# A change to a kernel

A Trainium2 kernel in Tile. Each change is traced through the code before it is run; then its result is given, and at the end why.

## The inputs

From the reference program:

~~~python
D_MODEL = 1024
BATCH = 1
SEQ = 256
DEPTH = 2
GRID_W = 64
CTX_LEN = 256
Q_BLOCK = 128
ROPE_BASE = 10000.0
EPS = 1e-6
MLA_HEADS = 8
MLA_NOPE = 64
MLA_ROPE = 32
MLA_QK = MLA_NOPE + MLA_ROPE
MLA_V = 64
MLA_Q_RANK = 384
MLA_KV_RANK = 256
GQA_HEADS = 8
GQA_KV_HEADS = 2
GQA_GROUP = GQA_HEADS // GQA_KV_HEADS
GQA_DIM = 64
FOUR_GROUPS = 4
FOUR_GROUP_DIM = 128
FOUR_WIDTH = FOUR_GROUPS * FOUR_GROUP_DIM
D_FF = 2816
CONV_W = 3
N_BRANCH = 3
KV_COLS = MLA_KV_RANK + MLA_ROPE + 2 * GQA_KV_HEADS * GQA_DIM
Q_COLS = MLA_Q_RANK + GQA_HEADS * GQA_DIM
FOUR_START = KV_COLS + Q_COLS
GATE_START = FOUR_START + FOUR_WIDTH
IN_COLS = GATE_START + N_BRANCH * D_MODEL
A_HEADS = 8
A_HEAD_DIM = 64
A_WIDTH = A_HEADS * A_HEAD_DIM
DILATED_PATTERNS = ((128, 1), (512, 4), (2048, 16))
A_HALF_STEPS = 64
A_BLOCK = 64
REL_BUCKETS = 32
REL_MAX_DISTANCE = 1024
B_HEADS = 4
B_KEY_DIM = 128
B_VAL_DIM = 256
B_K_WIDTH = B_HEADS * B_KEY_DIM
B_V_WIDTH = B_HEADS * B_VAL_DIM
CHUNK = 32
def setup_inputs(seed=0):
    out = dict(first_inputs(seed))
    for name, value in second_inputs(seed + 1).items():
        if name != "x":
            out[name + "_2"] = value
    return out
def setup_inputs(seed=0):
    import zlib
    import numpy as np
    out = dict(_drawn_inputs(seed))
    spreads = {}
    factors = {'ctx': 2.968,
     'b_mod': 3.808,
     'g_norm1': 8.0,
     'g_norm2': 6.056,
     'g_cq': 8.0,
     'g_ckv': 8.0,
     'g_qn_mla': 8.0,
     'g_kn_mla': 8.0,
     'g_qn_gqa': 8.0,
     'g_kn_gqa': 8.0,
     'conv_b': 8.0,
     'gla_gate_up_2': 2.674,
     'gla_gate_bias_2': 7.741,
     'gla_norm_2': 28.764,
     'hgrn_lower_bounds_2': 8.0,
     'hgrn_norm_2': 25.542,
     'rel_bias_2': 8.0}
    for name, (base, spread) in spreads.items():
        noise = np.random.default_rng([zlib.crc32(name.encode()), seed]).standard_normal(out[name].shape)
        drawn = base * np.exp(spread * noise) if base else spread * noise
        out[name] = __import__('jax').numpy.asarray(drawn.astype(out[name].dtype))
    for name, factor in factors.items():
        out[name] = (out[name] * factor).astype(out[name].dtype)
    return out
~~~

## The kernel

This version passes the check below. Parts that the changes do not touch are left out, as marked.

~~~python
import math
from contextlib import ExitStack
import numpy as np
import concourse.bass as bass
import concourse.tile as tile
from concourse import mybir
from concourse._compat import with_exitstack
F32 = mybir.dt.float32
F32R = mybir.dt.float32r
I32 = mybir.dt.int32
AF = mybir.ActivationFunctionType
ALU = mybir.AluOpType
# ... lines 13 to 15 left out
P = 128
D = 1024
KD = D // P
SEQ = 256
# ... lines 20 to 31 left out
def constants():
# ... lines 33 to 42 left out
    def rope(rot):
        n_f = rot // 4
        row = np.repeat(np.arange(SEQ // 64, dtype=np.float32), 64)
# ... lines 46 to 71 left out
    def __init__(self, nc, name, a, slack=0):
# ... lines 73 to 88 left out
        (a, b, _), (c, d, _) = (s.indices(n) for s, n in zip(ix, self.shape))
# ... lines 90 to 99 left out
def setup(nc, inputs):
    arrays, packs, A = {}, [], {}
    def put(name, a):
        a = np.ascontiguousarray(a)
        arrays[f"{name}_dram"] = a
        A[name] = nc.dram_tensor(f"{name}_dram", a.shape, mybir.dt.from_np(a.dtype), kind="ExternalInput").ap()
# ... lines 106 to 136 left out
def tile_kernel(ctx: ExitStack, tc: tile.TileContext, A, C, out):
    nc = tc.nc
    def pool(name, bufs=1, space=None, side=None, stack=ctx):
# ... lines 140 to 146 left out
        return stack.enter_context(tc.tile_pool(name=name, bufs=bufs, **kw))
# ... lines 148 to 155 left out
    last_ops = {}
    def psum(shape, tag="acc"):
        return ps.tile(shape, F32, tag=tag, name=tag, bufs=PBUFS[tag])
    BUFS = {"w": 8, "t": 20, "acc": 2, "wraw": 4, "wspl": 4}
    PBUFS = {"acc": 5, "tp": 2, "po": 1}
    def sc(shape, name, tag="w", bufs=None, dt=F32):
        return scr.tile(shape, dt, tag=tag, name=name, bufs=bufs or BUFS[tag])
# ... lines 163 to 172 left out
    RAW = 1024
    def wload(src):
        k, c = src.shape[0] // P, src.shape[1]
        raw = wp.tile([P, RAW], F32, tag="wraw", name="wraw", bufs=BUFS["wraw"])
        v = raw[:, : k * c].rearrange("p (k c) -> p k c", k=k)
        first = load_after.pop() if load_after else None
        with tc.issue_after(first.ins) if first else ExitStack():
            last_ops["load"] = nc.sync.dma_start(out=v, in_=src.part())
        return v
    load_after = []
    def wsplit(v, into=None):
        k, c = v.shape[1], v.shape[2]
        if into is not None:
            hi, lo = into if isinstance(into, list) else (into[:, 0], into[:, 1])
# ... lines 187 to 190 left out
        act, dve = held.pop() if held else (None, None)
        with tc.issue_after(act.ins) if act else ExitStack():
            nc.scalar.copy(out=w(hi), in_=v)
        with tc.issue_after(dve.ins) if dve else ExitStack():
# ... lines 195 to 197 left out
    def hold(n):
        held[:] = [(last_ops["act"], last_ops["dve"])] * n
    def mm3(o, lh, ll, rh, rl, first, last):
        nc.tensor.matmul(o, lh, rh, start=first, stop=False)
        nc.tensor.matmul(o, lh, rl, start=False, stop=False)
        last_ops["pe"] = nc.tensor.matmul(o, ll, rh, start=False, stop=last)
    def proj_fm_steps(w, c0, ncols, act, evict, T):
        ah, al = act
        K = w.shape[0] // P
        cr = min(512, RAW // K // P * P)
        cp = min(256, 1024 // K // P * P)
        for cb in range(0, ncols, cr):
            cw = min(cr, ncols - cb)
            raw = wload(w[:, c0 + cb : c0 + cb + cw])
            for pc in range(0, cw, cp):
                pw = min(cp, cw - pc)
                wh, wl = wsplit(raw[:, :, pc : pc + pw])
                for c in range(0, pw, P):
                    o = psum([P, 512])
                    for k in range(K):
                        mm3(o[:, :T], wh[:, k, c : c + P], wl[:, k, c : c + P], ah(k), al(k), k == 0, k == K - 1)
                    evict((cb + pc + c) // P, o[:, :T])
                    yield
    def proj_fm(*a):
        for _ in proj_fm_steps(*a):
            pass
    def fm_half(ws, act, os_, a, ks=range(KD), n=256):
        ah, al = act
        sl = slice(a, a + n)
        for o, (wh, wl) in zip(os_, ws):
            for k in ks:
                mm3(o[:, sl], wh[:, k], wl[:, k], ah(k)[:, sl], al(k)[:, sl], k == 0, k == KD - 1)
            yield
    def tm_half(ws, n, act, tts, evict, os_=None, k=0):
        ah, al = act
        os_ = os_ or [psum([P, 512]) for _ in tts]
        for wh, wl in ws:
# ... lines 235 to 239 left out
            yield
# ... lines 241 to 243 left out
    def halves_last(ws, act, evict):
        ah, al = act
        for a in (0, 256):
            ct = 0
            for wh, wl in ws():
                K, cp = wh.shape[1], wh.shape[2]
                for c in range(0, cp, P):
                    o = psum([P, 512])
# ... lines 252 to 256 left out
                    yield
    def chain(*gens):
        for g in gens:
            yield from g
    def beside(work, bg, skip=0):
        for i, _ in enumerate(work):
            if i >= skip:
                next(bg, None)
    def pipeline(units, fill=None, every=1):
        n = max(len(u) for u in units)
        for s in range(len(units) + n - 1):
# ... lines 268 to 270 left out
            if fill is not None and s % every == 0:
                next(fill, None)
    def proj_tm_steps(w, c0, widths, act, tts, evict):
        ah, al = act
        K = w.shape[0] // P
        for wi, n in enumerate(widths):
            os_ = [psum([P, 512]) for _ in tts]
            kr = min(KD, RAW // n)
            kp = min(4, 1024 // n)
            for k0 in range(0, K, kr):
                raw = wload(w[k0 * P : min(K, k0 + kr) * P, c0 : c0 + n])
                for k1 in range(0, raw.shape[1], kp):
                    kn = min(kp, raw.shape[1] - k1)
                    wh, wl = wsplit(raw[:, k1 : k1 + kn, :])
# ... lines 285 to 289 left out
                    if k0 + k1 + kn < K:
                        yield
# ... lines 292 to 294 left out
            yield
    def proj_tm(*a):
        for _ in proj_tm_steps(*a):
            pass
    def to_hilo(hi, lo, src):
        last_ops["act"] = nc.scalar.copy(out=hi, in_=src)
        last_ops["dve"] = nc.vector.tensor_tensor(out=lo, in0=src, in1=hi.bitcast(F32), op=ALU.subtract)
    def rsqrt_cols(ss, n, mul, eps, name):
# ... lines 303 to 305 left out
        last_ops["pow"] = nc.gpsimd.tensor_tensor(out=r[:, :n], in0=t[:, :n], in1=mhalf[:, :n], op=ALU.pow)
        return r[:, :n]
    def transposed(src_tiles, dst_evict, rows=P):
        o = psum([P, 512], tag="tp")
        for j, s in enumerate(src_tiles):
            last_ops["tp"] = nc.tensor.transpose(o[: s.shape[1], j * P : j * P + s.shape[0]], s, ident[: s.shape[0], : s.shape[0]])
        dst_evict(o)
# ... lines 313 to 326 left out
    pick = const1("pick", [P, 2, 32])
    nc.vector.memset(pick, 0.0)
    for v in range(2):
        nc.vector.memset(pick[:, v, v : v + 1], 1.0)
    par, rowbc = [], []
    for l in range(DEPTH):
        t = const1(f"par{l}", [P, 245])
        par.append(
            dict(bm=t[:, 0:48], g1=t[:, 48:56], g2=t[:, 56:64], gcq=t[:, 64:67], gckv=t[:, 67:69], cb=t[:, 69:113],
                 cw=t[:, 113:245].rearrange("p (j c) -> p j c", j=3), all=t)
        )
        rb = const1(f"rowbc{l}", [P, 320])
        rowbc.append(dict(qm=rb[:, 0:96], km=rb[:, 96:192], qg=rb[:, 192:256], kg=rb[:, 256:320], all=rb))
    def after(t, x):
        t = t.rearrange("p a b -> p (a b)") if len(t.shape) == 3 else t
        nc.vector.tensor_copy(out=t[:, 0:1], in_=x[: t.shape[0], 0:1])
    def load_par(l):
        small.dma_start(out=par[l]["all"], in_=A["par"][l])
        small.dma_start(out=rowbc[l]["all"], in_=A["rows"][l].partition_broadcast(P))
        for n, w in (("qm", 96), ("qg", 64)):
            nc.vector.tensor_scalar(out=rowbc[l][n], in0=rowbc[l][n], scalar1=w ** -0.5, scalar2=None, op0=ALU.mult)
    rope = const1("rope", [P, 2, 192])
    modT = [const1(f"mod{l}", [P, 48, 2]) for l in range(DEPTH)]
    class Mod:
# ... lines 351 to 357 stand in the diff
                if k == 0:
                    self.acc = [self.src.tile([P, 1024], F32, tag=f"macc{v}", name="macc", bufs=2) for v in vs]
                raw = self.src.tile([P, 2, 1024], F32, tag="mraw", name="mraw", bufs=self.bufs)
                nc.sync.dma_start(
                    out=raw, in_=A["w_mod"][l, k * P : (k + 2) * P, g * 1024 : (g + 1) * 1024].rearrange("(j p) c -> p j c", p=P)
                )
                for j in range(2):
                    for v in vs:
                        a, c = self.acc[v], cT[:, k + j, v : v + 1]
                        if k + j == 0:
                            p = nc.vector.tensor_scalar(out=a, in0=raw[:, j], scalar1=c, scalar2=None, op0=ALU.mult)
                        else:
# ... lines 370 to 390 stand in the diff
                    in0=o2[:, :256].rearrange("p (b j r) -> p b j r", b=2, j=4)[:, :, :, 0:2],
# ... lines 392 to 398 stand in the diff
            po_mod[:] = [psum([P, 512], tag="po")[:, :256]]
        (o,) = po_mod
        for k in ks:
            tag = ("whi", "wlo")[k % 2]
            raw = wp.tile([P, 1024], F32, tag=tag, name="mraw0", bufs=BUFS["wspl"])
            with tc.issue_after(last_ops["load"].ins) if "load" in last_ops else ExitStack():
                last_ops["load"] = nc.sync.dma_start(out=raw, in_=A["w_mod0"][h, k])
            for j in range(4):
                last_ops["pe"] = nc.tensor.matmul(
                    o[32 * j : 32 * j + 32, :], cT[:, k, :], raw[:, j * 256 : j * 256 + 256], start=(k == 0), stop=(k == KD - 1)
                )
        if ks[-1] < KD - 1:
            return
        t = sc([P, 512], "modrow")[:, :256]
        nc.scalar.copy(out=t, in_=o)
        def ev(o2):
# ... lines 415 to 419 left out
                    in1=par[0]["bm"][:, sl].rearrange("p (i b) -> p b i", i=2).unsqueeze(3).to_broadcast([P, 2, 2, 2]), op=ALU.add,
                )
        transposed([t[:, b * P : (b + 1) * P] for b in range(2)], ev)
    class Squares:
        def __init__(self, apart=True):
            self.acc = sc([P, 512], "nacc", tag="acc")
            self.last, self.apart = {}, apart
        def add(self, k, a, T):
            sl = slice(a, a + T)
            if k == 0:
                nc.scalar.activation(out=self.acc[:, sl], in_=X[k][:, sl], func=AF.Square)
                return
            sq = sc([P, 512], "nsq")
            nc.scalar.activation(out=sq[:, :T], in_=X[k][:, sl], func=AF.Square)
# ... lines 434 to 440 stand in the diff
                nc.tensor.matmul(o[:, i : i + 1], self.acc[:, t : t + P], ones[:, 0:1], start=True, stop=not self.apart)
                if self.apart:
                    last_ops["pe"] = nc.tensor.matmul(o[:, i : i + 1], self.last[t], ones[:, 0:1], start=False, stop=True)
    def norm_factor(acc, t0, t1, res, tag="acc", slack=0):
        nt = (t1 - t0) // P
        o = psum([P, 512], tag="po")
        acc.columns(o, t0, t1)
        r = rsqrt_cols(o[:, :nt], nt, 1.0 / D, EPS, "nr")
        dg = sc([P, 4, P], "ndiag")
        nc.vector.tensor_tensor(
            out=dg[:, :nt, :], in0=ident.unsqueeze(1).to_broadcast([P, nt, P]), in1=r.unsqueeze(2).to_broadcast([P, nt, P]), op=ALU.mult
        )
        for _ in range(1 + slack):
            yield
        rb = psum([P, 512], tag=tag)
        with tc.issue_after(last_ops["pe"].ins) if "pe" in last_ops else ExitStack():
# ... lines 457 to 463 stand in the diff
        w = 1 if a == 0 else 0
# ... lines 465 to 471 stand in the diff
        nc.vector.scalar_tensor_tensor(
            out=ab[:, kk], in0=modT[l][:, s0 + KD : s0 + 2 * KD, w][:, kk], scalar=1.0, in1=g[:, kk], op0=ALU.add, op1=ALU.mult
        )
        for k in ks:
            A_, B_ = ab[:, k : k + 1], modT[l][:, s0 + k, w : w + 1]
            t = sc([P, 512], "nt")[:, :256]
            if scaled:
                with tc.issue_after(half0.ins) if a else ExitStack():
                    nc.vector.tensor_scalar(out=t, in0=X[k][:, sl], scalar1=A_, scalar2=None, op0=ALU.mult)
            else:
                nc.vector.scalar_tensor_tensor(out=t, in0=X[k][:, sl], scalar=A_, in1=res[0][:, :256], op0=ALU.mult, op1=ALU.mult)
            last_ops["act"] = nc.scalar.activation(out=hh[:, k, sl], in_=t, func=AF.Identity, bias=B_, scale=1.0)
            last_ops["dve"] = nc.vector.scalar_tensor_tensor(out=hl[:, k, sl], in0=t, scalar=B_, in1=hh[:, k, sl].bitcast(F32), op0=ALU.add, op1=ALU.subtract)
            if k % 2:
                yield
# ... lines 487 to 495 left out
    rb = []
    for _ in norm_factor(acc0, 0, 512, rb):
        pass
    for k in range(KD):
        nc.vector.tensor_tensor(out=X[k], in0=X[k], in1=rb[0], op=ALU.mult)
# ... lines 501 to 520 left out
    norm1 = {}
    def layer(l):
        full = l == 0
        q0 = 0 if full else 256
        T = 512 - q0
        nb = 512 // T
        qtts = list(range(q0 // P, 4))
        W = {n: A[n][l] for n in ("w_in", "w_uq", "w_ukv", "w_br_mla", "w_br_gqa", "w_four", "w_o", "w_up", "w_down")}
        pr, rb = par[l], rowbc[l]
        segs = [(a, 1 if a == 0 else 0) for a in range(q0, 512, 256)]
        hh, hl = hts
        if l:
            for _ in norm1[l]:
                pass
            norm1b = norm_steps(l, 0, accs[l], 256)
        act_all = (lambda k: hh[:, k, :], lambda k: hl[:, k, :])
        act_q = (lambda k: hh[:, k, q0:], lambda k: hl[:, k, q0:])
        dr = {n: drp.tile([4 * P, 512], F32, tag=f"dr{n}", name=f"dr{n}", bufs=2) for n in ("four", "gqa", "mla")}
        xas = ExitStack()
        xap = None if full else pool("xa", stack=xas)
        att = ExitStack()
        qk = pool(f"qk{l}", stack=att, side="right")
        KTg = qk.tile([P, 512], F32, name="KTg")
        QTg = qk.tile([P, 4, T], F32, name="QTg")
        Vg = qk.tile([P, 4, 128], F32, name="Vg")
        krope = qk.tile([P, 4, 32], F32, name="krope")
# ... lines 547 to 550 left out
        cqh = pk.tile([P, 3, T], F32R, name="cqh")
        cql = pk.tile([P, 3, T], F32R, name="cql")
        def ev_rank(hi, lo, gain, ssq, n):
            def ev(ct, o):
# ... lines 555 to 566 left out
            return ev
        def rank_rstd(ssq, nt, width, name):
            o = psum([P, 512], tag="po")
# ... lines 570 to 576 left out
        def drain():
            if pend:
                pipeline(list(pend))
                pend.clear()
        def ev_kvg(tt, wi, o):
            nc.scalar.copy(out=krope[:, tt, :], in_=o[:, 0:32])
            nc.scalar.copy(out=Vg[:, tt, :], in_=o[:, 160:288])
# ... lines 584 to 586 left out
            def b():
                head_scale(k, 2, 64, r, rb["kg"])
                if tt >= 2:
                    rope_apply(k, 2, 0, 32, rope[:, tt - 2, 64:192])
            def c():
                transposed([k.rearrange("p h n -> p (h n)")], lambda o2: nc.scalar.copy(out=KTg[:, tt * P : (tt + 1) * P], in_=o2[:, :P]))
            pend.append([b, c])
        ssk = sc([P, 512], "ssk", tag="acc", bufs=2)
        slot = lambda tag, n: qk.tile([P, n, 2, 1024], F32R, tag=tag, name="wstay")
        kt_, qt_, vm_ = slot("KT", 2), slot("QT", 3 - nb), slot("Vm", 1)
        stay = [vm_[:, 0], kt_[:, 0], kt_[:, 1], qt_[:, 0], qt_[:, 1] if full else None]
        w_in = W["w_in"]
        def load_ck():
            return [wsplit(wload(w_in[:, j * P : j * P + P]), stay[3 * j] if full else None) for j in range(2)]
        w_kvg = []
        ck = [psum([P, 512]) for _ in range(2)]
        if full:
            kvg = [psum([P, 512], tag="tp" if t == 3 else "acc") for t in range(4)]
            def half(h, parts):
                w_h = []
                for a, b, into in parts:
                    load_after.append(last_ops["load"])
                    w_h.append(wsplit(wload(w_in[(4 * h + a) * P : (4 * h + b) * P, 256:544]), into))
                for a in (0, 256):
                    for _ in norm_steps(0, 0, None, a, True, range(4 * h, 4 * h + 4)):
# ... lines 612 to 617 left out
            load_after.append(last_ops["load"])
            w_ck = load_ck()
            first_mod(1, range(4, KD))
            with tc.issue_after(last_ops["pe"].ins):
                for _ in fm_half(w_ck[:1], act_all, ck[:1], 0, range(1), 512):
                    pass
            with tc.issue_after(last_ops["tp"].ins):
# ... lines 625 to 638 left out
        for ct, o in enumerate(ck):
            ev_k(ct, o)
        if not full:
            for _ in tm_half(w_kvg, 288, act_all, range(2, 4), ev_kvg):
                pass
        if full:
            xd = [A["tok"][k] for k in range(KD)]
        else:
            xd = drp.tile([P, KD, T], F32, tag="xd", name="xd")
            xd = [xd[:, k, :] for k in range(KD)]
            for k in range(KD):
                nc.scalar.dma_start(out=xd[k], in_=X[k][:, q0:])
        rkv = rank_rstd(ssk, 4, 256, "rkv")
        def ev_qg(tt, wi, o):
            q = sc([P, 512], "qraw")
            nc.scalar.copy(out=q.rearrange("p (j g n) -> p j g n", j=4, g=2), in_=o.rearrange("p (g j n) -> p j g n", j=4, g=2))
            q3 = q.rearrange("p (h n) -> p h n", h=8)
            r = head_rstd(q3, 8, 64)
            def b():
                head_scale(q3, 8, 64, r, rb["qg"])
                if tt >= 2:
                    rope_apply(q3, 8, 0, 32, rope[:, tt - 2, 64:192])
            def c():
                transposed(
                    [q[:, j * P : (j + 1) * P] for j in range(4)],
                    lambda o2: nc.vector.tensor_copy(out=QTg[:, :, tt * P - q0 : (tt + 1) * P - q0], in_=o2.rearrange("p (h t) -> p h t", h=4)),
                )
            pend.append([b, c])
        drain()
        if full:
            load_after.append(last_ops["load"])
            hold(3)
        proj_tm(W["w_in"], Q_START + 384, [512], act_all, qtts, ev_qg)
        ssq = sc([P, 512], "ssq", tag="acc", bufs=2)
        proj_fm(W["w_in"], Q_START, 384, act_q, ev_rank(cqh, cql, pr["gcq"], ssq, 384), T)
        drain()
        rq = rank_rstd(ssq, len(qtts), 384, "rq")
        dft = qk.tile([P, 3, SEQ], F32, tag="Vm", name="dft")
# ... lines 677 to 679 left out
        dhl = qk.tile([P, 2, 3, SEQ], F32R, tag="KT", name="dhl")
        dh, dl = dhl[:, 0], dhl[:, 1]
        to_hilo(dh, dl, dft)
        fhl = qk.tile([P, 2, len(qtts), 512], F32R, tag="QT", name="fhl")
        fh, fl = fhl[:, 0], fhl[:, 1]
        proj_tm(W["w_in"], FOUR_START, [512], act_q, range(len(qtts)), lambda tt, wi, o: to_hilo(fh[:, tt, :], fl[:, tt, :], o))
        def dft_unit(a):
            st = {}
            def rows(i):
                def f():
                    if not i:
                        st["z"] = [[sc([P, 4, P], "dz", dt=F32R) for _ in range(2)] for _ in range(2)]
                    o = psum([P, 512])
                    for j in range(2):
                        g = 2 * i + j
                        for t in range(2):
                            tt = (a - q0) // P + t
                            gs = slice(g * P, g * P + P)
                            mm3(o[:, j * 256 : j * 256 + 256], fh[:, tt, gs], fl[:, tt, gs], dh[:, t], dl[:, t], t == 0, t == 1)
                    for z, w in zip(st["z"], (0, 1)):
                        gs = slice(2 * i, 2 * i + 2)
                        to_hilo(z[0][:, gs], z[1][:, gs], o.rearrange("p (g w k) -> p g w k", g=2, w=2)[:, :, w])
                return f
            def columns():
                (ch, cl), (sh, sl) = st["z"]
                U, V, w = psum([P, 512]), psum([P, 512]), psum([P, 512], tag="tp")[:, 0:4]
# ... lines 706 to 711 left out
            def out():
                U, V, w = st["o"]
                u = sc([P, 512], "fu").rearrange("p (g k) -> p g k", g=4)
                nc.scalar.copy(out=u, in_=U)
                for gs in (slice(0, 2), slice(2, 4)):
                    fo = sc([P, 2, 256], "fo")
                    nc.scalar.copy(out=fo[:, :, P], in_=w[:, gs])
                    nc.scalar.copy(out=fo[:, :, 0], in_=u[:, gs, 0])
                    nc.vector.tensor_tensor(out=fo[:, :, 1:P], in0=u[:, gs, 1:P], in1=V[:, gs, 1:P], op=ALU.subtract)
                    nc.vector.tensor_tensor(out=fo[:, :, 255:P:-1], in0=u[:, gs, 1:P], in1=V[:, gs, 1:P], op=ALU.add)
                    nc.scalar.dma_start(out=dr["four"].rearrange("(g p) t -> p g t", p=P)[:, gs, a : a + 256], in_=fo)
            return [rows(0), rows(1), columns, out]
        pipeline([dft_unit(a) for a, _ in segs])
        KT = qk.tile([P, 8, 512], F32, tag="KT", name="KT")
        QT = qk.tile([P, 8, T], F32, tag="QT", name="QT")
        Vm = qk.tile([P, 4, 8, 64], F32, tag="Vm", name="Vm")
        gates = {}
        gt = [xp.tile([P, nb, T], F32, tag=f"x{k}", name=f"gt{k}") for k in range(KD)]
        for bi in range(nb):
            gates[bi] = [gt[k][:, bi, :] for k in range(KD)]
        y = gates[0]
        po_now, done = {}, []
        def gate_steps():
            for bi in gates:
                yield from proj_fm_steps(
                    W["w_in"], GATE_START + (2 - bi) * D, D, act_q, lambda ct, o: half_tanh(gates[bi][ct], o), T
                )
        def half_tanh(dst, o):
# ... lines 740 to 750 stand in the diff
                gated(gs[ct], o, gs[ct])
                yt = y[ct0 + ct]
                if bi:
                    nc.vector.tensor_tensor(out=yt, in0=yt, in1=gs[ct], op=ALU.add)
                if bi == 2:
                    to_hilo(yh[:, ct0 + ct, :], yl[:, ct0 + ct, :], yt)
            return ev
        def branch_steps(bi, n, wn):
            while n != "four" and done.count(n) < len(qtts):
                yield
            b = load_branch(bp.tile([P, 2, 4, T], F32R, name=f"b{n}"), n)
            yield from proj_fm_steps(W[wn], 0, D, b, branch_evict(bi, gates[bi]), T)
        every = 4 if full else 1
        fill = chain(gate_steps(), branch_steps(0, "four", "w_four"))
        if not full:
# ... lines 766 to 777 left out
        def ukv_unit(tt, n):
            st = []
            def a():
                if n not in ukv:
                    ukv[n] = wsplit(wload(W["w_ukv"][:, n * 512 : (n + 1) * 512]))
                o = psum([P, 512])
# ... lines 784 to 791 left out
                st.extend(latent(kr, 4, tt, rb["km"], KT[:96, n * 4 : n * 4 + 4, tt * P : (tt + 1) * P]))
            return [a, lambda: st[0](), lambda: st[1]()]
        uqw = {}
        def uq_unit(n, ti, tt):
            st = []
            def a():
                if n not in uqw:
                    uqw[n] = [wsplit(wload(W["w_uq"][a : a + b, n * 384 : (n + 1) * 384])) for a, b in ((0, 2 * P), (2 * P, P))]
                wa, wb = uqw[n]
                o = psum([P, 512])
                for k in range(3):
                    wh, wl = (wa[0][:, k], wa[1][:, k]) if k < 2 else (wb[0][:, 0], wb[1][:, 0])
                    sl = slice(tt * P - q0, (tt + 1) * P - q0)
# ... lines 805 to 808 left out
                st.extend(latent(q3, 4, tt, rb["qm"], QT[:96, n * 4 : n * 4 + 4, tt * P - q0 : (tt + 1) * P - q0]))
            return [a, lambda: st[0](), lambda: st[1]()]
        units = [ukv_unit(tt, n) for n in range(2) for tt in range(4)] + [uq_unit(n, ti, tt) for n in range(2) for ti, tt in enumerate(qtts)]
        pipeline(units, fill, every)
        prep.close()
        brn = ExitStack()
        bp = pool(f"bp{l}", stack=brn, side="right")
        def unit(name, tt, i, heads):
# ... lines 817 to 819 left out
            def a():
                st["p"] = []
                Ss = [psum([P, 512])[:, :nk] for _ in heads]
                for S, (q, k, v) in zip(Ss, heads):
                    nc.tensor.matmul(S, q, k[:, :nk], start=True, stop=True)
                for S in Ss:
# ... lines 826 to 829 left out
                    st["p"].append((p, m))
            def b():
                st["pT"] = []
                for j, (p, m) in enumerate(st["p"]):
# ... lines 834 to 836 left out
                    cp = nc.scalar.copy if j else nc.vector.tensor_copy
# ... lines 838 to 841 left out
                    st["pT"].append(pT)
            def c():
                if i == 0:
                    po_now[name] = psum([P, 512], tag="po")
                po = po_now[name]
                for kt in range(nkt):
                    for j in range(2):
                        nc.tensor.matmul(
                            po[64 * j : 64 * j + 64, i * P : (i + 1) * P], heads[j][2][:, kt, :], st["pT"][j][:, kt, :],
                            start=(kt == 0), stop=(kt == nkt - 1),
                        )
                if i == 3:
                    oT = sc([P, 512], "oT")
                    nc.scalar.copy(out=oT, in_=po)
                    done.append(name)
                    nc.scalar.dma_start(
                        out=dr[name].rearrange("(k p) t -> p k t", p=P)[:, :, tt * P : (tt + 1) * P], in_=oT.rearrange("p (k t) -> p k t", k=4)
# ... lines 859 to 861 left out
        for tt in qtts:
            ts = slice(tt * P - q0, (tt + 1) * P - q0)
            for i in range(4):
                units.append(unit("gqa", tt, i, [(QTg[gs, i, ts], KTg[gs, :], Vg[:, :, gs]) for gs in (slice(0, 64), slice(64, P))]))
        for tt in qtts:
            ts = slice(tt * P - q0, (tt + 1) * P - q0)
            for i in range(4):
                units.append(unit("mla", tt, i, [(QT[:96, h, ts], KT[:96, h, :], Vm[:, :, h, :]) for h in (2 * i, 2 * i + 1)]))
        pipeline(units, fill, every)
        for _ in fill:
            pass
        if full:
            between(gates[0][KD - 1])
        brn.close()
        if full:
            att.close()
        mg = ExitStack()
        mp = pool(f"mp{l}", stack=mg, side="right")
        yh = mp.tile([P, KD, T], F32R, name="yh")
# ... lines 881 to 888 stand in the diff
                def ev_g(ct, o):
                    gs.append(sc([P, 512], "gate")[:, :T])
                    half_tanh(gs[ct], o)
                    mod.step(ct % 2)
                def ev_b(ct, o):
                    ev_br(ct, o)
                    mod.step(ct % 2)
                proj_fm(W["w_in"], GATE_START + (2 - bi) * D + dq * 512, 512, act_q, ev_g, T)
                if not full:
                    into = [slot(("Vm", "QT")[dq], 1)[:, 0], [t[:, :, dq * P : dq * P + P] for t in hts]]
# ... lines 899 to 905 stand in the diff
            nc.scalar.dma_start(out=X[k][:, q0:], in_=xd[k])
        hgt = sc([P, KD, 2], "hgt", tag="hgt", bufs=1)
        nc.vector.tensor_scalar(out=hgt, in0=modT[l][:, 2 * KD : 3 * KD, :], scalar1=0.5, scalar2=None, op0=ALU.mult)
        def ev_res(gate, acc=None):
            def ev(ct, o, t0=q0):
                n = o.shape[1]
                for a, w in segs:
                    if t0 <= a < t0 + n:
                        nc.vector.scalar_tensor_tensor(
                            out=X[ct][:, a : a + 256], in0=o[:, a - t0 : a - t0 + 256], scalar=gate[:, ct, w : w + 1],
                            in1=X[ct][:, a : a + 256], op0=ALU.mult, op1=ALU.add,
                        )
                if acc is not None:
                    acc.add(ct, t0, n)
            return ev
        acc = Squares()
        y_act = (lambda k: yh[:, k, :], lambda k: yl[:, k, :])
        if full:
            raws = []
            free = mp.tile([P, 2, 2048], F32, tag="bhl", name="woraw")
            for i in range(4):
                raw = mp.tile([P, 2048], F32, tag="mraw", name="woraw", bufs=2) if i < 2 else free[:, i - 2, :]
                raw = raw.rearrange("p (k c) -> p k c", k=KD)
                nc.sync.dma_start(out=raw, in_=W["w_o"][:, i * 256 : i * 256 + 256].part())
                raws.append(raw)
            n2 = norm_steps(l, 1, acc, 0)
            ws = lambda: (wsplit(raw[:, :, c : c + P]) for raw in raws for c in (0, P))
            beside(halves_last(ws, y_act, ev_res(hgt, acc)), n2, KD)
        else:
            xah, xal = (xap.tile([P, KD, 258], F32R, tag=f"xa{i}", name=n) for i, n in enumerate(("xah", "xal")))
# ... lines 936 to 939 left out
            nc.scalar.copy(out=xah[:, :, 256:258], in_=b2c)
            nc.vector.tensor_tensor(out=xal[:, :, 256:258], in0=b2c, in1=xah[:, :, 256:258].bitcast(F32), op=ALU.subtract)
            res = ev_res(hgt, acc)
            def ev_xa(ct, o):
                res(ct, o)
                x = X[ct][:, q0:]
# ... lines 946 to 949 left out
            proj_fm(W["w_o"], 0, D, y_act, ev_xa, T)
            us = [psum([P, 512]) for _ in range(4)]
            rb = []
            factor = norm_factor(acc, 256, 512, rb, "tp")
            for i, (o, (wh, wl)) in enumerate(zip(us, w_up0)):
                with tc.issue_after(last_ops["pe"].ins):
# ... lines 956 to 959 left out
            nc.scalar.copy(out=rbs, in_=rb[0][:, :256])
        if full:
            for _ in n2:
                pass
        n2 = norm_steps(l, 1, acc, 256, rb=None if full else rbs)
        if full:
            ua = [[psum([P, 512]) for _ in range(2)] for _ in range(2)]
            ws = []
            for i in range(4):
                c = i // 2 * D_FF + i % 2 * P
                into = None
                if i in (1, 2):
                    into = [mp.tile([P, 1024], F32R, tag=f"macc{v}", name="wstay", bufs=2) for v in range(2)]
                elif i == 3:
                    into = mod.slot()
                ws.append(wsplit(wload(W["w_up"][:, c : c + P]), into))
# ... lines 976 to 981 left out
        mg.close()
        if not full:
            att.close()
# ... lines 985 to 989 left out
        def conv(u, m, name):
            t = sc([P, 512], name)
            nc.scalar.activation(out=t[:, :T], in_=u, func=AF.Identity, scale=pr["cw"][:, 1, m : m + 1], bias=pr["cb"][:, m : m + 1])
            t3 = t[:, :T].rearrange("p (s n) -> p s n", s=nseg)
# ... lines 994 to 1000 left out
            return t[:, :T]
        mod = Mod(up, 3, *(((0, 5), *((1, g) for g in range(6))) if full else ()))
        groups = [range(max(0, g - 2 * full), min(NFF, g + 4 - 2 * full)) for g in range(0, NFF, 4)]
        if full:
            accs[l + 1] = nacc = Squares()
        hid = {}
        def pair(m0):
            av = []
            if full and m0 == 0:
                av = [[conv(o, sel * NFF + ct, "cv") for ct, o in enumerate(ua[sel])] for sel in range(2)]
            elif m0 == 0:
                av = [[], []]
                for j, o in enumerate(us):
                    bw = sc([P, 16], "bw", tag="t")
                    nc.vector.tensor_copy(out=bw[:, 0:1], in_=o[:, 256:257])
                    u = sc([P, 512], "u")[:, :T]
                    nc.vector.tensor_tensor(out=u, in0=o[:, :256], in1=rbs, op=ALU.mult)
                    nc.scalar.activation(out=u, in_=u, func=AF.Identity, bias=bw[:, 0:1], scale=1.0)
                    av[j // 2].append(conv(u, j // 2 * NFF + j % 2, "cv"))
            else:
                for sel in range(2):
# ... lines 1022 to 1028 stand in the diff
                a, v = av[0][c], av[1][c]
                nc.scalar.activation(out=a, in_=a, func=AF.Silu)
                nc.vector.tensor_tensor(out=a, in0=a, in1=v, op=ALU.mult)
                xh = up.tile([P, 512], F32R, tag="xh", name="xh", bufs=10)[:, :T]
                xl = up.tile([P, 512], F32R, tag="xl", name="xl", bufs=10)[:, :T]
                to_hilo(xh, xl, a)
                hid[m0 + c] = xh, xl
        def down(grp):
# ... lines 1037 to 1044 stand in the diff
                res = ev_res(modT[l][:, 5 * KD :, :])
                def ev_down(ct, o):
                    res(ct, o)
                    mod.step(ct % 4 == 3)
                proj_fm(wd, 0, D, h_act, ev_down, T)
        todo = [m0 for grp in groups for m0 in grp[::2]]
        for grp in groups:
            while todo and todo[0] < grp[-1] + (4 if full and grp is groups[0] else 2):
                pair(todo.pop(0))
            down(grp)
        ff.close()
        xas.close()
    def rel_rows(y0):
        rel = sc([32, 8], "rel", tag="t")
# ... lines 1059 to 1063 left out
        o = psum([P, 512], tag="tp")
        nc.tensor.matmul(o[:8, :], rel, oh[:32, :], start=True, stop=True)
        r = sc([P, 512], "relrow")
        nc.scalar.copy(out=r[:8, :], in_=o[:8, :])
        for h in range(8):
            row = drp.tile([512], F32, name=f"row{h}", tag=f"row{h}")
            small.dma_start(out=row, in_=r[h : h + 1, :])
            d = drp.tile([129 * 512], F32, name=f"rel{h}", tag=f"rel{h}")
            small.dma_start(out=d[: P * 512].rearrange("(p c) -> p c", c=512), in_=row.partition_broadcast(P))
            toep.append(d)
    toep = []
    two = lambda x: x.unsqueeze(1).to_broadcast([P, 2, x.shape[1]])
    def scan_prep(sp, cmask, times_q, times_k, g, gscale, bufs):
# ... lines 1077 to 1082 left out
        res = (qe, ke, qd, kd, m2, m3)
        def steps():
            nc.vector.memset(sm[:, 2:4], 0.0)
            for d in range(2):
                nc.vector.tensor_tensor_scan(out=c[:, d], data0=cmask, data1=g[:, d], initial=0.0, op0=ALU.mult, op1=ALU.add)
                yield
# ... lines 1089 to 1104 left out
            with tc.issue_after(e.ins):
                last_ops["exp"] = nc.scalar.activation(out=sm, in_=sm, func=AF.Exp, scale=gscale)
            yield
            times_q(qe)
            yield
            times_k(ke)
            yield
            f = lambda i, d: sm[:, i, d].rearrange("p h a -> p (h a)")
            w8 = lambda x: x.rearrange("p (a j) -> p a j", j=CH)
            for d in range(2):
                for dst, src, i in ((qd, qe, 0), (kd, ke, 1)):
                    nc.vector.tensor_tensor(out=w8(dst[:, d]), in0=w8(src[:, d]), in1=f(i, d).unsqueeze(2).to_broadcast([P, 16, CH]), op=ALU.mult)
                yield
            for d in range(2):
# ... lines 1119 to 1127 left out
                yield
        return res, steps()
    def scan_scores(bmask, res, h):
        st = {}
        def a():
            X, Y = psum([P, 512]), psum([P, 512], tag="tp")
# ... lines 1134 to 1137 left out
            qe, ke, qd, kd, m2, m3 = res
# ... lines 1139 to 1153 left out
        def b():
            X, Y = st["x"]
            at = sc([P, 2, 2, P], "at")
            nc.scalar.copy(out=at.rearrange("p s w t -> p (s w t)"), in_=X)
            nc.vector.copy_predicated(at[:, :, 0, :], bmask, Y[:, 0:256].rearrange("p (s t) -> p s t", s=2))
            st["at"] = at
        def c(po, v):
            for tt in range(2):
                for s in range(2):
                    nc.tensor.matmul(po(tt), st["at"][:, s, 0 if s == tt else 1, :], v(s), start=(s == 0), stop=(s == 1))
        return a, b, c
    def head_out(po, n, V, gate, dst):
        ss = sc([P, 16], "hss", tag="t")
        for i in range(n):
            j = sc([P, 512], "sqj")
            nc.scalar.activation(out=j[:, :V], in_=po[:, i * V : (i + 1) * V], func=AF.Square, accum_out=ss[:, i : i + 1])
        r = rsqrt_cols(ss[:, :n], n, 1.0 / V, NORM_EPS, "ho")
        for i in range(n):
            s = slice(i * V, (i + 1) * V)
            nc.vector.scalar_tensor_tensor(out=dst[:, s], in0=po[:, s], scalar=r[:, i : i + 1], in1=gate[:, s], op0=ALU.mult, op1=ALU.mult)
    class OutNorm:
# ... lines 1175 to 1180 left out
        def first(self, wi, order):
            for tt in range(2):
                self.o[tt, wi] = psum([P, 512])
            for i in range(0, len(order), 2):
# ... lines 1185 to 1189 left out
                yield
        def last(self, order, dst, by_tt=False, on_pe=()):
# ... lines 1192 to 1196 left out
            with tc.issue_after(last_ops["pe"].ins):
                for tt in on_pe:
                    for wi in range(2):
                        last_ops["pe"] = nc.tensor.matmul(self.o[tt, wi], alpha, z(tt, wi), start=False, stop=False)
            for tt in range(2):
                st = sc([P, 16], "bnst", tag="t")
                for wi in range(2):
                    with tc.issue_after(last_ops["pe"].ins) if by_tt else ExitStack():
# ... lines 1205 to 1216 left out
    def ln_rows(op, bufs, i):
        gb = []
        for tag, n in (("qd", "ln_gain_2"), ("kd", "ln_bias_2")):
            t = op.tile([P, 2, 512], F32, tag=tag, name=n, bufs=bufs)
            nc.scalar.dma_start(out=t, in_=A[n][i].partition_broadcast(P).rearrange("p (w c) -> p w c", w=2))
            gb.append(t)
        return gb
    def fm_to(dst, func=AF.Copy):
        def ev(ct, o):
            with tc.issue_after(last_ops["exp"].ins) if func != AF.Copy else ExitStack():
# ... lines 1227 to 1229 left out
        for _ in range(n):
# ... lines 1231 to 1233 left out
        for _ in work:
            for _ in range(ratio):
                next(bg, None)
        for _ in bg:
            pass
    def second():
# ... lines 1240 to 1274 left out
        def gla(sub):
# ... lines 1276 to 1300 left out
            qk = chain(
# ... lines 1302 to 1304 left out
            vs = proj_tm_steps(w, 2560 + sub * 512, [512], act, range(2), lambda tt, wi, o: nc.scalar.copy(out=v[:, tt, :], in_=o))
            times_q = lambda e: nc.vector.scalar_tensor_tensor(out=e, in0=two(q), scalar=P ** -0.5, in1=e, op0=ALU.mult, op1=ALU.mult)
            times_k = lambda e: nc.vector.tensor_tensor(out=e, in0=two(k), in1=e, op=ALU.mult)
            res, prep = scan_prep(ap, cmask, times_q, times_k, g, 1.0 / 16.0, 1)
            def heads():
# ... lines 1310 to 1314 left out
                for j in range(2):
                    h = h0 + j
                    po = psum([P, 512], tag="po")
# ... lines 1318 to 1324 left out
                    ks = slice(4 + 2 * h, 6 + 2 * h)
# ... lines 1326 to 1331 left out
        def gate_b():
            for wi in range(2):
                gn = sc([P, 512], "gn")
                nc.scalar.dma_start(out=gn, in_=A["gla_norm_2"][0, wi * 512 : wi * 512 + 512].partition_broadcast(P))
                def ev(tt, _, o):
# ... lines 1337 to 1340 left out
        def dilated():
            def unit(qt, blk):
# ... lines 1343 to 1389 left out
                def c():
                    po = psum([P, 512], tag="po")
# ... lines 1392 to 1400 left out
                    ks = slice(2 * blk, 2 * blk + 2)
# ... lines 1402 to 1413 left out
        for _ in qk0:
# ... lines 1415 to 1433 left out
        def dst4(tt, o, z, mu, r):
# ... lines 1435 to 1437 left out
            for wi in range(2):
                nc.scalar.activation(out=z[wi], in_=o[wi], func=AF.Identity, scale=r, bias=nm[:, 0:1])
                def ev(o):
# ... lines 1441 to 1447 left out
                    ks = slice(4 * wi, 4 * wi + 4)
# ... lines 1449 to 1458 left out
        for _ in ln.first(1, range(4, 12)):
# ... lines 1460 to 1473 left out
        for _ in range(2):
# ... lines 1475 to 1478 left out
        for _ in v_half(1):
# ... lines 1480 to 1486 left out
        def values(grp, cols=slice(0, 512)):
# ... lines 1488 to 1490 left out
            ev = lambda tt, wi, o: nc.scalar.copy(out=v[tt][:, cols], in_=o)
# ... lines 1492 to 1512 left out
        def scan(sub, q, g, fn):
# ... lines 1514 to 1526 left out
            res, prep = scan_prep(cp, cmask, times_q, times_k, lg, 1.0, 2)
# ... lines 1528 to 1534 left out
            po = psum([P, 512], tag="po")
# ... lines 1536 to 1544 left out
            ks = slice(2 * sub, 2 * sub + 2)
# ... lines 1546 to 1621 left out
~~~

## The check

Each version is built for the chip and then run in the instruction-level simulator with its race detector on. The run must end, and the outputs must be finite and agree with the reference within bounds. A version can fail by a data race, a semaphore race, a deadlock, NaN or inf, wrong values, a read of memory that it has not written, or a refusal by the build. The simulator fills memory that was never written with NaN and refuses most reads of bytes that still belong to an earlier tile. Tile gives a tile its slot at its first write; tiles of one tag take their slots in the order in which the code first writes them, while other ready work may be reordered; a deadlock over slots is found when the kernel is built. The race detector takes semaphore waits and drains, with what follows from them, as order. Queue order serves between TensorE's matmuls and transposes, except in the row-tile case below; on another engine it does not order a compute instruction's write after an earlier compute instruction's read, whatever the distance. It also counts as data races, when nothing orders them, two engines on one PSUM bank and 32-partition quadrant, reads included; two matmuls from different row tiles of one tiling mode into one bank and quadrant; and two Pool instructions in which different Q7 cores both read or both write the same 16 partitions, the cores being counted from each operand's start partition. A wait on an engine's compute instruction covers its earlier compute instructions. Most reads of SBUF or PSUM bytes last written under another tensor's name are refused, padding included.

## Change 1, to the kernel above

~~~diff
--- before.py
+++ after.py
@@ -351,7 +351,11 @@
         def __init__(self, src, bufs, *parts):
             self.acc, self.src, self.bufs = None, src, bufs
             self.todo = [(l, g, k) for l, g in parts for k in range(0, KD, 2)]
+            self.tail = []
         def step(self, n=1):
+            if self.tail:
+                with tc.issue_after(last_ops["pe"].ins):
+                    self.tail.pop(0)()
             for _ in range(min(n, len(self.todo))):
                 l, g, k = self.todo.pop(0)
                 vs = range(1 if l and g > 1 else 2)
@@ -370,21 +374,23 @@
                             p = nc.vector.scalar_tensor_tensor(out=a, in0=raw[:, j], scalar=c, in1=a, op0=ALU.mult, op1=ALU.add)
                         tc.keep_in_program_order(p)
                 if k == KD - 2:
-                    o = psum([P, 512], tag="po")[:, :256]
-                    for v in vs:
-                        for j in range(4):
-                            nc.tensor.matmul(
-                                o[32 * j : 32 * j + 32, :], pick[:, v], self.acc[v][:, j * 256 : (j + 1) * 256], start=(v == 0), stop=(v == vs[-1])
-                            )
-                    self.o = o
-                    self.close(l, g)
+                    self.tail = list(self.ends(l, g, vs, self.acc))
         def finish(self):
-            self.step(len(self.todo))
+            while self.todo or self.tail:
+                self.step()
         def slot(self):
             return self.src.tile([P, 2, 1024], F32R, tag="mraw", name="wstay", bufs=self.bufs)
-        def close(self, l, g):
-            t = sc([P, 512], "modrow")[:, :256]
-            nc.scalar.copy(out=t, in_=self.o)
+        def ends(self, l, g, vs, acc):
+            t = []
+            def row():
+                o = psum([P, 512], tag="po")[:, :256]
+                for v in vs:
+                    for j in range(4):
+                        last_ops["pe"] = nc.tensor.matmul(
+                            o[32 * j : 32 * j + 32, :], pick[:, v], acc[v][:, j * 256 : (j + 1) * 256], start=(v == 0), stop=(v == vs[-1])
+                        )
+                t.append(sc([P, 512], "modrow")[:, :256])
+                nc.scalar.copy(out=t[0], in_=o)
             def ev(o2):
                 nc.vector.tensor_tensor(
                     out=modT[l][:, 8 * g : 8 * g + 8, :].rearrange("p (j b) w -> p b j w", j=4),
@@ -392,7 +398,7 @@
                     in1=par[l]["bm"][:, 8 * g : 8 * g + 8].rearrange("p (j b) -> p b j", j=4).unsqueeze(3).to_broadcast([P, 2, 4, 2]),
                     op=ALU.add,
                 )
-            transposed([t[:, b * P : (b + 1) * P] for b in range(2)], ev)
+            return row, lambda: transposed([t[0][:, b * P : (b + 1) * P] for b in range(2)], ev)
     po_mod = []
     def first_mod(h, ks=range(KD)):
         if ks[0] == 0:
@@ -434,7 +440,7 @@
             if k == KD - 1 and self.apart:
                 self.last.update({a + t: sq[:, t : t + P] for t in range(0, T, P)})
             else:
-                eng = nc.gpsimd if T == 256 else nc.vector
+                eng = nc.gpsimd if T == 256 and k < KD - 2 else nc.vector
                 eng.tensor_tensor(out=self.acc[:, sl], in0=self.acc[:, sl], in1=sq[:, :T], op=ALU.add)
         def columns(self, o, t0, t1):
             for i, t in enumerate(range(t0, t1, P)):
@@ -457,7 +463,7 @@
             last_ops["pe"] = nc.tensor.matmul(rb[:, : t1 - t0], ones, dg[:, :nt, :].rearrange("p a b -> p (a b)"), start=True, stop=True)
         res.append(rb)
         yield
-    def norm_steps(l, which, acc, a, scaled=False, ks=range(KD), rb=None):
+    def norm_steps(l, which, acc, a, scaled=False, ks=range(KD), rb=None, slack=None):
         g = par[l]["g1" if which == 0 else "g2"]
         s0 = 3 * KD * which
         hh, hl = hts
@@ -465,7 +471,7 @@
         sl = slice(a, a + 256)
         res = [] if rb is None else [rb]
         if not scaled and rb is None:
-            yield from norm_factor(acc, a, a + 256, res, slack=int(a == 0))
+            yield from norm_factor(acc, a, a + 256, res, slack=int(a == 0) if slack is None else slack)
         half0 = last_ops.get("dve")
         ab = sc([P, KD], "ab", tag="ab", bufs=2)
         kk = slice(ks[0], ks[-1] + 1)
@@ -740,11 +746,15 @@
             nc.scalar.activation(out=dst, in_=o, func=AF.Tanh, scale=0.5)
         def gated(dst, o, gate):
             nc.vector.scalar_tensor_tensor(out=dst, in0=gate, scalar=1.0, in1=o, op0=ALU.add, op1=ALU.mult)
-        def load_branch(bhl, n):
+        def branch_raws(n):
+            raws = []
             for k in range(4):
-                raw = sc([P, 512], "braw")
-                nc.scalar.dma_start(out=raw[:, :T], in_=dr[n][k * P : (k + 1) * P, q0:512])
-                to_hilo(bhl[:, 0, k, :], bhl[:, 1, k, :], raw[:, :T])
+                raws.append(sc([P, 512], "braw")[:, :T])
+                nc.scalar.dma_start(out=raws[k], in_=dr[n][k * P : (k + 1) * P, q0:512])
+            return raws
+        def load_branch(bhl, n, raws=None):
+            for k, raw in enumerate(raws or branch_raws(n)):
+                to_hilo(bhl[:, 0, k, :], bhl[:, 1, k, :], raw)
             return lambda k: bhl[:, 0, k, :], lambda k: bhl[:, 1, k, :]
         def branch_evict(bi, gs, ct0=0):
             def ev(ct, o):
@@ -881,8 +891,9 @@
         yl = mp.tile([P, KD, T], F32R, name="yl")
         mod = Mod(mp, 2, *(((0, 2), (0, 3), (0, 4)) if full else ()))
         w_up0 = []
+        raws = None
         for bi, n, wn in ((1, "gqa", "w_br_gqa"), (2, "mla", "w_br_mla"))[nb - 1 :]:
-            b = load_branch((mp if full else qk).tile([P, 2, 4, T], F32R, tag="bhl" if full else "KT", name="bhl"), n)
+            b = load_branch((mp if full else qk).tile([P, 2, 4, T], F32R, tag="bhl" if full else "KT", name="bhl"), n, raws)
             for dq in range(2):
                 gs = []
                 ev_br = branch_evict(bi, gs, dq * 4)
@@ -899,7 +910,9 @@
                     raw = xap.tile([P, KD, 256], F32, tag=f"xa{dq}", name="upraw")
                     nc.sync.dma_start(out=raw, in_=W["w_up"][:, dq * D_FF : dq * D_FF + 256].part())
                     w_up0 += [wsplit(raw[:, :, c * P : c * P + P], into[c]) for c in range(2)]
-                proj_fm(W[wn], dq * 512, 512, b, ev_b, T)
+                for i, _ in enumerate(proj_fm_steps(W[wn], dq * 512, 512, b, ev_b, T)):
+                    if bi < 2 and dq and i == 2:
+                        raws = branch_raws("mla")
         mod.finish()
         x_tiles(T if full else 512)
         for k in range(KD):
@@ -1022,7 +1035,7 @@
                     cs = []
                     def ev_up(ct, o):
                         cs.append(conv(o, sel * NFF + m0 + ct, "cv"))
-                        mod.step(ct)
+                        mod.step(1 if m0 == 4 and sel == 0 else ct)
                     proj_fm(W["w_up"], sel * D_FF + m0 * P, 256, act_q, ev_up, T)
                     av.append(cs)
             for c in range(2):
@@ -1037,8 +1050,9 @@
             h_act = (lambda k: hid[grp[k]][0], lambda k: hid[grp[k]][1])
             wd = W["w_down"][grp[0] * P : (grp[-1] + 1) * P, :]
             if full and grp is groups[-1]:
-                norm1[l + 1] = norm_steps(l + 1, 0, nacc, 0)
+                norm1[l + 1] = norm_steps(l + 1, 0, nacc, 0, slack=2)
                 assert not mod.todo
+                mod.finish()
                 ws = [wsplit(wload(wd[:, c : c + 256]), mod.slot() if c else None) for c in range(0, D, 256)]
                 beside(halves_last(lambda: ws, h_act, ev_res(modT[l][:, 5 * KD :, :], nacc)), norm1[l + 1], KD)
             else:
~~~

### Trace

1. Hunks in order.
   - `Mod.__init__` and `step`: a list `self.tail`, popped one entry per call, under an edge on `last_ops["pe"]`.
   - `step` at `k == KD - 2`: the `po` matmuls move into `row` of `ends`. `finish` becomes a loop, and the `modrow` tile (tag `w`) lives until a second entry transposes it into `tp`.
   - `Squares.add`: k = 6 moves from Pool to VectorE at T = 256.
   - `norm_steps`: new argument `slack`.
   - `load_branch` is split: four `braw` tiles of tag `w` are loaded before the first split.
   - Merge loop: the `mla` raws are loaded during the last `gqa` projection.
   - `pair`: one more `mod.step(1)` at m0 = 4, sel = 0, ct = 0.
   - Last down group: `slack=2`, and `mod.finish()` after the assert.

2. Can a tail be overwritten before it is emptied? A group has parts k = 0, 2, 4, 6. The part k = 6 sets two entries. The next call pops `row` and then runs k = 0 of the next group. The call after it pops the transpose and runs k = 2. The next overwrite comes two parts later. Every caller passes 0 or 1 (`ct % 2`, `ct` in 0 to 1, `ct % 4 == 3`, 1), and `finish` uses n = 1. No overwrite occurs.

3. Does `row` read the right accumulators? `self.acc` is rebound at k = 0 of the next group, but `ends` received the old list as `acc`, and `l`, `g`, `vs` are arguments too. `row` is also emitted before that k = 0 part. The tag `macc{v}` has 2 slots, with one tile being read and one being written. For layer 1 with g > 1, `vs` is range(1), so `start` and `stop` both hold at v = 0. Each of the four column tiles writes its own 32 partitions, and the copy then reads all 128 of them.

4. Is `modT[0]` group 5 written before its first reader? `ev_down` reads `modT[l][:, 5 * KD :, :]` in the first `down`. For groups[0] = 0..1 the bound is 1 + 4 = 5, so pairs 0, 2 and 4 run first. Pair 0 uses `ua` and makes no step.
   - In pair 2, ct = 1 of each sel gives k = 0 and k = 2.
   - In pair 4, sel 0, ct = 0 now gives k = 4 and ct = 1 gives k = 6, setting the tail.
   - In pair 4, sel 1, ct = 0 calls `step(0)`, which still pops `row`; ct = 1 pops the transpose and its `ev`.
   
   For K = 8, cr = 128, so ct does run 0 and 1 through separate column blocks. The write therefore stands before `down`. Without the extra step it would have been late; the changed count closes this exactly.

5. Does the assert hold? Seven groups give 28 parts. Pairs 2 to 20 give 10 × 2 = 20, plus one extra. The five downs before the last give two each, 10 in all. That is 31 calls with n = 1, so `todo` is empty. `mod.finish()` then empties any tail, before `mod.slot()` tiles are written and before the `norm1` generator body first runs, since a generator does nothing until `next`. Layer 1's modulation is all written before its readers.

6. In the merge phase of layer 0, are the readers served? There are 12 parts and 2 × 2 × 4 = 16 calls with n = 1. `mod.finish()` stands before `hgt` reads group 2 and before the second norm reads groups 3 and 4. In layer 1, both lists are empty, so `step` and `finish` do nothing.

7. Do the longer-lived tiles of tag `w` (8 slots) form a cycle?
   - Merge gates: four `gate` tiles and one `modrow` make 5.
   - Early raws: w_br_gqa has K = 4 and cr = 256, giving four yields, i = 0..3. At i = 2 the gates 0 to 2 have had their last read. Left are gate 3, four raws and possibly `modrow`, 6 in all.
   - At bi = 2 the raws are split before any new gate is allocated. `bhl` waits for the `gqa` matmuls, all emitted earlier.
   - Feed-forward: four `cv` tiles and one `modrow` make 5.

8. Does the four-wide load inside the attention `fill` overrun 8? In layer 0, gate_steps uses 8 nexts. The first pipeline has 18 rounds and makes 5 of them, so the `four` branch starts in the attention pipeline. At a fill point two `p` tiles of one unit and two `pT` tiles of the previous unit wait. Even if all four carry tag `w`, four raws make 8. The next request for a slot comes after `to_hilo` has read the raws. Lines 826 to 841 hide the tags, so this count is an upper estimate for those tiles only, not a proof.

9. Are the raws right? `branch_raws("mla")` reads `dr["mla"]`, all of whose column blocks were written by the attention pipeline and drained before the merge. Tile orders the DMA reads after those writes. The slice `[:, :T]` is written whole and read whole. For layer 1 the slice of pairs holds `mla` alone, `raws` stays None and the loads happen inside. The later `raws = []` comes after the last use.

10. Do the new queue edges or the `po` slot close a cycle? The edge points from earlier matmuls to later ones on TensorE. `row` writes `po`, then the ScalarE copy frees it. The transpose uses `tp`, whose single reader is emitted in the same call. `last_ops["pe"]` always names an already traced matmul, including the one set by `row`. No edge points backwards in program order, so none can wait on a later one.

11. Is the accumulation change legal? VectorE adds two SBUF tiles at partition 0, so both inputs start in one quadrant. k = 5 on Pool precedes k = 6 on VectorE over the same bytes. This is a cross-engine dependence, and Tile generates the semaphore. The kept `self.last` tiles are unchanged.

12. What does `slack=2` shift? Nexts begin at i = 8 of 16. Three yields cover i = 8, 9, 10, and `rb` is written at i = 11. The k pairs run at i = 12 to 15, and the rest is taken by `for _ in norm1[l]`. `dg` and `rb` live across one `w` or one `acc` tile at a time besides the kept squares, well under 8 and 5. The projection reads `hid`, not `hts`, so writing `hh` here disturbs nothing.

13. Weighing: the riskiest new access is the first `down` reading `modT[0]` group 5, closed by `mod.step(1 if m0 == 4 and sel == 0 else ct)` together with the pop at n = 0. The remaining doubt is tag `w` with four raws beside attention tiles, which would end in a slot deadlock at build; the count reaches 8 of 8 without exceeding it. The forecast is that the version passes.

Verdict before the run: it passes the check (chance of passing: 84 in 100).

### Result

The version passed the check.

## Why change 1 passed

A near version read memory that it had not written, or went out of bounds:

~~~text
RuntimeError: Attempt to read data for sbuf tensor mod0_108 (id: 27) accessed memory that's uninitialized
~~~

From that version to this one:

~~~diff
--- before.py
+++ after.py
@@ -1036,5 +1036,5 @@
                     def ev_up(ct, o):
                         cs.append(conv(o, sel * NFF + m0 + ct, "cv"))
-                        mod.step(ct)
+                        mod.step(1 if m0 == 4 and sel == 0 else ct)
                     proj_fm(W["w_up"], sel * D_FF + m0 * P, 256, act_q, ev_up, T)
                     av.append(cs)
~~~

The closest place is group 5 of `modT[0]`. `down` takes `res = ev_res(modT[l][:, 5 * KD :, :])`, and its evictions read it as the gate. For groups[0] = 0..1 the loop bound is 1 + 4 = 5, so pairs 0, 2 and 4 come first. Pair 0 makes no step.

With `mod.step(ct)`, pairs 2 and 4 run one part per `sel`: k = 0, 2, 4, 6. The old code closed the group inside the k = 6 part. The change instead sets `self.tail = list(self.ends(l, g, vs, self.acc))` and needs two further calls, first `row`, then the transpose whose eviction writes `modT`. In the near version k = 6 falls on the last call before `down`, so neither entry has been emitted. Tile orders accesses in the order traced and cannot supply a later write to an earlier read. The message agrees: a read of `mod0_108` met uninitialized memory. It names the tensor; that the reader is the first `down` is likely.

With `mod.step(1 if m0 == 4 and sel == 0 else ct)`, pair 4 runs k = 4 and k = 6 in `sel` 0. In `sel` 1, `step(0)` still pops `row`, since the pop stands outside the loop over n, and `step(1)` pops the transpose. The write precedes `down` with no call to spare.

The rule comes from the code's emission order and the check's refusal of a read of memory that was not written.

On a chip. No chip run of this version is shown, and a pass in the simulator leaves that open.

The trace in hindsight. The forecast was right. Step 4 decided it: it counted the four parts against the calls in pairs 2 and 4, saw that `step(0)` still pops, and said that without the extra step the write would be late, which the near version's run confirms. 

Step 8 rested on left-out lines: the tags of `p` and `pT` were guessed, giving an upper estimate of 8 slots. The pass settles this doubt for this build, since a slot deadlock would have been found there; it does not show how many slots were in use. The 31 calls against 28 parts recount correctly, and the passed assert agrees.

To carry over. When the end of a stepwise job is deferred into later calls, count the calls, those with n = 0 included, from the last part to the first traced reader of its result, not only the calls that exhaust the work list.
